# A change to a kernel

A Trainium2 kernel in Tile. Each change is traced through the code before it is run; then its result is given, and at the end why.

## The inputs

From the reference program:

~~~python
D_MODEL = 1024
BATCH = 1
SEQ = 2048
DEPTH = 1
CTX_LEN = 256
GRID_W = 64
N_MIXERS = 4
GROUP_W = D_MODEL // N_MIXERS
HEADS = 4
HEAD_V = GROUP_W // HEADS
HEAD_QK = HEAD_V // 2
N_DIR = 2
D_FF = 4 * D_MODEL
N_MOD = 6
CHUNK = 64
EPS = 1e-6
GN_EPS = 64e-5
M_INIT = -1e30
ML_SIZES = (HEADS * HEAD_QK, HEADS * HEAD_QK, GROUP_W, GROUP_W, N_DIR * HEADS, N_DIR * HEADS)
RW_DECAY_LORA = 64
RW_ICLR_LORA = 64
RW_GATE_LORA = 128
RW_DECAY_SCALE = math.exp(-0.5)
RW_SIZES = (GROUP_W, GROUP_W, GROUP_W, RW_DECAY_LORA, RW_ICLR_LORA, RW_GATE_LORA)
GLA_GATE_LORA = 16
GLA_LOGIT_NORM = 16.0
GL_SIZES = (HEADS * HEAD_QK, HEADS * HEAD_QK, GROUP_W, GLA_GATE_LORA, GROUP_W)
GD_CONV = 3
GD_SIZES = (3 * GROUP_W, GROUP_W, N_DIR * HEADS, N_DIR * HEADS)
ML_W = sum(ML_SIZES)
RW_W = sum(RW_SIZES)
GL_W = sum(GL_SIZES)
GD_W = sum(GD_SIZES)
P_IN = ML_W + RW_W + GL_W + GD_W
kernel_name = 'hybrid_mlstm_rwkv7_gla_gdn_prefix_block'
_first_inputs = setup_inputs
~~~

The reference program's inputs, by name, type and shape:

~~~text
x: float32 [1, 2048, 1024]
c: float32 [1, 1024]
ctx: float32 [1, 256, 1024]
c_ctx: float32 [1024]
ada_w: float32 [1, 1024, 6144]
ada_b: float32 [1, 6144]
norm1_w: float32 [1, 1024]
norm2_w: float32 [1, 1024]
w_in: float32 [1, 1024, 3632]
w_out: float32 [1, 1024, 1024]
ml_ig_b: float32 [1, 2, 4]
ml_fg_b: float32 [1, 2, 4]
ml_norm_w: float32 [1, 256]
rw_mu_prev: float32 [1, 1024]
rw_mu_next: float32 [1, 1024]
rw_w0: float32 [1, 2, 256]
rw_w_up: float32 [1, 2, 64, 256]
rw_a0: float32 [1, 2, 256]
rw_a_up: float32 [1, 2, 64, 256]
rw_g_up: float32 [1, 128, 256]
rw_k_k: float32 [1, 256]
rw_k_a: float32 [1, 256]
rw_r_k: float32 [1, 256]
rw_gn_w: float32 [1, 256]
rw_gn_b: float32 [1, 256]
gl_gate_up: float32 [1, 2, 16, 128]
gl_gate_b: float32 [1, 2, 128]
gl_norm_w: float32 [1, 256]
gd_conv_w: float32 [1, 3, 3, 768]
gd_a_log: float32 [1, 2, 4]
gd_dt_bias: float32 [1, 2, 4]
gd_norm_w: float32 [1, 256]
mlp_w1: float32 [1, 1024, 4096]
mlp_w2: float32 [1, 4096, 1024]
final_norm_w: float32 [1024]
~~~

## The kernel

This version passes the check below. Parts that the changes do not touch are left out, as marked.

~~~python
# ... lines 1 to 3 stand in the diff
import numpy as np
import concourse.bass as bass
import concourse.tile as tile
from concourse import mybir
F32 = mybir.dt.float32
F32R = mybir.dt.float32r
BF16 = mybir.dt.bfloat16
I32 = mybir.dt.int32
AF = mybir.ActivationFunctionType
ALU = mybir.AluOpType
AX = mybir.AxisListType
PSUM = bass.MemoryType.PSUM
DRAM = bass.MemoryType.DRAM
D = 1024
L = 2304
NCTX = 256
NCH = 36
KT = 8
# ... lines 22 to 28 left out
KEEP = [None, "R", "R", "L", "L", None]
HAVE = [(), (), ("R",), (), ("L",), ("L", "R")]
PARTS = [(0, 1), (2,), (3,), (4,), (5,)]
TM = (6, 18, 20, 24, 26)
QT = (4, 5, 9, 11, 14, 16, 22)
# ... lines 34 to 37 left out
def host_constants():
# ... lines 39 to 43 left out
    for d in range(2):
        inc, st = incl[d].astype(np.float32), strict[d].astype(np.float32)
        c[f"rwmask{d}"] = np.tile(np.concatenate([inc, st, st, inc], 1), (2, 1))
        c[f"neg{d}"] = np.tile(np.where(incl[d], 0, -1e30).astype(np.float32), (2, 1))
        c[f"inc{d}"] = np.tile(inc.astype(np.int32), (2, 1))
# ... lines 49 to 59 left out
    c["first"] = fr
# ... lines 61 to 66 left out
def _fm(v):
    return np.ascontiguousarray(v.reshape(-1, 128).T)
def host_layout(I):
    f = {k: np.asarray(v) for k, v in I.items()}
    A = {}
    A["xT"] = np.concatenate([f["ctx"][0], f["x"][0]], 0).T.reshape(KT, 128, L)
# ... lines 73 to 75 left out
    A["ada"] = np.stack([aw.reshape(KT, 128, 48, 128).transpose(2, 1, 0, 3).reshape(48, 128, 1024)[b] if by_pe(b)
                         else aw.T.reshape(48, 128, 1024)[b] for b in range(48)])
# ... lines 78 to 80 left out
    ML, RW, GL, GD = 0, 784, 1808, 2592
    p32 = np.arange(128).reshape(2, 2, 32).transpose(1, 0, 2).reshape(-1)
    seq = np.r_[0:128]
    grp = [GD + 256 + seq, GD + 384 + seq, GD + 512 + seq, GD + 640 + seq, GD + seq, GD + 128 + seq,
# ... lines 85 to 89 left out
    pairs = [np.concatenate([grp[i].reshape(2, 64), grp[i + 1].reshape(2, 64)], 1).reshape(-1) for i in TM]
    A["wp"] = np.stack([w[:, g].reshape(2, 4, 128, 256).transpose(0, 2, 1, 3).reshape(2, 128, KT, 128) for g in pairs])
    A["wg"] = np.stack([w[:, g].reshape(KT, 128, 128).transpose(1, 0, 2) for i, g in enumerate(grp)
# ... lines 93 to 106 left out
    for r, (a, b) in enumerate(CHUNKS):
        for i, k in enumerate(("ml_ig_b", "ml_fg_b", "gd_a_log", "gd_dt_bias")):
# ... lines 109 to 114 left out
    A["ggb"] = np.ascontiguousarray(f["gl_gate_b"][0][:, p32].T)
# ... lines 116 to 120 left out
    A.update({"k_" + k: v for k, v in host_constants().items()})
    A["k_inc"] = np.concatenate([A.pop("k_inc0"), A.pop("k_inc1")], 1)
    A["pack"] = np.concatenate([A.pop(k).reshape(128, -1) for k, _ in PACK], 1)
    return {k: np.ascontiguousarray(v) for k, v in A.items()}
ORDER = mybir.DependencyInfo(mybir.DependencyClass.NoSync, mybir.DependencyReason.DATA)
SL = [slice(0, 64), slice(64, 128)]
C3 = "p (c t) -> p c t"
class Bank:
    def __init__(self, t):
        self.t, self.last = t, {}
class Kern:
    def __init__(self, ctx, tc, A, out):
        self.ctx, self.tc, self.nc, self.A, self.out = ctx, tc, tc.nc, A, out
        nc = self.nc
        self.V, self.S, self.G, self.T, self.DQ = nc.vector, nc.scalar, nc.gpsimd, nc.tensor, nc.sync
    def tt(self, o, a, b, op, e=None):
        return (e or self.V).tensor_tensor(out=o, in0=a, in1=b, op=op)
    def ts(self, o, a, s1, op0, s2=None, op1=None, e=None):
        if op1 is None:
            return (e or self.V).tensor_scalar(o, a, s1, None, op0)
        return (e or self.V).tensor_scalar(o, a, s1, s2, op0, op1)
    def stt(self, o, a, s, b, op0, op1):
        return self.V.scalar_tensor_tensor(o, a, s, b, op0, op1)
# ... lines 144 to 147 left out
    def dma(self, o, i, q=None):
        return (q or self.DQ).dma_start(out=o, in_=i)
    def dmas(self, o, i, ax=1):
        for k in range(o.shape[ax]):
            ix = (slice(None),) * ax + (k,)
            self.dma(o[ix], i[ix])
    def grp(self, t, par, mms):
        for k, (o, l, r) in enumerate(mms):
            i = self.T.matmul(o, l, r, start=k == 0, stop=k == len(mms) - 1)
            if k == 0:
                p = t.last.get(par)
# ... lines 159 to 164 stand in the diff
        return Bank(pool.tile([128, 512], F32, tag=tag, name=nm, bufs=bufs))
    def mm(self, o, l, r, start=True, stop=True):
        return self.T.matmul(o, l, r, start=start, stop=stop)
    def tr(self, o, i, n=128):
        b, m = i.base_partition(), i.shape[1]
        I = self.ident[b:b + n, b:b + n]
        if m < 128:
            return self.T.matmul(o, i, I, start=True, stop=True)
        return self.T.transpose(o, i, I)
    def inv_sqrt(self, o, m, t):
        self.tt(o, m, self.mhalf[:o.shape[0], :o.shape[1]], ALU.pow, e=self.G)
# ... lines 176 to 191 left out
    def consts(self):
        A, c = self.A, self.ctx.enter_context(self.tc.tile_pool(name="const", bufs=1))
        self.cp = c
        pk = c.tile([128, sum(math.prod(x) for _, x in PACK)], F32, name="pack")
# ... lines 196 to 206 left out
        self.first = v["k_first"]
# ... lines 208 to 214 left out
        self.dma(self.rgn.rearrange("p x f d -> p (x f d)"), A["rgn"].to_broadcast([128, 512]))
# ... lines 216 to 227 left out
    def scratch(self):
# ... lines 229 to 231 left out
        def mk(n, shape):
            X[n] = dp.tile(list(shape), F32, name="x_" + n)
        for r, (t0, n) in enumerate(ROUNDS):
# ... lines 235 to 239 left out
            mk(f"rows{r}", (2, nch, 2, 2, 5, 64))
# ... lines 241 to 252 left out
    def fill(self):
# ... lines 254 to 257 left out
        for ft in range(2):
            c = 256 + 129 * ft
            for par, p in enumerate(SL):
                self.dma(X["tm"][:, :, par, c:c + 1].rearrange("c t o -> t c o"), one[p, :NCH].unsqueeze(2))
        zb = z[:, :520].unsqueeze(1).to_broadcast([128, 4, 520])
# ... lines 263 to 266 left out
    def silu_small(self, p, o, x, nm):
        mk = lambda k: p.tile(list(x.shape), F32, name=k + nm)
# ... lines 269 to 272 left out
        self.V.reciprocal(n, e)
        self.tt(o, x, n, ALU.mult)
    def phase0(self):
# ... lines 276 to 279 left out
        with self.tc.tile_pool(name="p0", bufs=1) as p:
            cr = p.tile([16, 128], F32, name="crow")
            self.dma(cr, self.A["crow"])
            self.silu_small(p, self.sc.rearrange("p j k -> p (j k)"), self.vec["cfm"].rearrange("p j k -> p (j k)"), "a")
            self.silu_small(p, cr, cr, "b")
            self.dma(self.X["sc"], cr)
# ... lines 286 to 288 left out
    def cond(self, j, tag, bufs):
        t = (self.sp if tag[:2] == "s_" else self.pp).tile([128, 1024], F32, tag=tag, name="cond", bufs=bufs)
        self.dma(t, self.X["sc"].rearrange("(j k) d -> j (k d)", j=2)[j:j + 1].to_broadcast([128, 1024]))
        return t
    def mod_pe(self, bk, b, w=None):
# ... lines 294 to 297 left out
        self.grp(bk, 0, [(bk.t[:, 2 * b:2 * b + 2], w[:, k], self.sc[:, :, k]) for k in range(KT)])
    def mod_ve(self, b, js, w=None, rest=None):
# ... lines 300 to 302 left out
        for j, c in js:
            o = w if j == js[-1][0] else rest
            self.V.scalar_tensor_tensor(o, w, 1.0, c, ALU.mult, ALU.mult, accum_out=self.modv[:, b, j:j + 1])
    def mod_bias(self, lo, hi, nj):
        m = self.modv[:, lo:hi, 0:nj]
        self.tt(m, m, self.adab[:, lo:hi].unsqueeze(2).to_broadcast([128, hi - lo, nj]), ALU.add)
    def first_mods(self):
        c = self.cp
        bk = self.bank(self.pd, "pd", "ps_mod")
        js = [(j, self.cond(j, t, 1)) for j, t in enumerate(("s_b", "s_x"))]
        bufs = [self.wst.tile([128, 1024], F32, tag=t, name="adaw", bufs=self.wb) for t in ("wst", "whi", "wlo") for _ in range(2)]
        for t in ("hh", "hl"):
# ... lines 315 to 319 left out
        for k in range(KT):
# ... lines 321 to 331 left out
            self.V.tensor_copy(m[:, :, k - 1], bk.t[:, 0:32].rearrange("p (x k j) -> p x k j", x=2, j=2)[:, :, k - 1])
            m = m[:, :, k - 1:k + 1]
            ab = self.adab[:, 0:16].rearrange("p (x k) -> p x k", x=2)[:, :, k - 1:k + 1]
            self.tt(m, m, ab.unsqueeze(3).to_broadcast([128, 2, 2, 2]), ALU.add)
# ... lines 336 to 354 left out
    def psum(self, nm, tag="pp"):
        return self.ps.tile([128, 512], F32, tag=tag, name=nm, bufs=self.pb[tag])
    def inv_rms(self, src, n, o):
# ... lines 358 to 369 left out
        for i in range(nb):
            self.mm(bk[:bs, 2 * i:2 * i + 2], o[:, bs * i:bs * i + bs], self.ones)
# ... lines 372 to 375 left out
        self.act(rb, rs[:bs, :nb].unsqueeze(2).to_broadcast([bs, nb, 128]), AF.Copy)
        pr = self.psum("ps_rb", "pc")
        for i in range(nb):
            self.rms_last = self.tr(pr[:, bs * i:bs * i + bs], rb[:, i], bs).ins.name
        self.act(o, pr[:, :n], AF.Copy)
        yield
    def tokens(self, parts):
        o, l = 0, []
        for r in parts:
            l.append((r,) + ROUNDS[r] + (o,))
# ... lines 386 to 390 left out
    def round_rms(self, parts, keep=False):
        l, w = self.tokens(parts)
        self.rbr = self.pp.tile([128, 512], F32, tag="rbr", name="rbr", bufs=1)
        def src(k):
            if keep and k >= 6:
# ... lines 396 to 399 left out
            if not keep:
                return x, x
            self.kept.append(x)
            return x, self.pp.tile([128, 512], F32, tag="a5", name="sq", bufs=4)[:, :w]
        yield from self.inv_rms(src, w, self.rbr[:, :w])
        for r, _, n, o in l:
            if r:
                self.dma(self.X[f"rbr{r}"], self.rbr[:, o:o + n])
    def make_h(self, parts):
        l, w = self.tokens(parts)
        hh = self.hp.tile([128, KT, 512], F32R, tag="hh", name="hh")
# ... lines 411 to 425 left out
        self.cols = {r: slice(o, o + n) for r, _, n, o in l}
        self.cols[None] = slice(0, w)
    def load_w(self, src, m=128, lo=None):
        w = self.wst.tile([128, KT, m], F32, tag="wst", name="w_f", bufs=self.wb)
        self.dma(w, src)
        hi = self.wst.tile([128, KT, m], F32R, tag="whi", name="w_hi", bufs=self.wb)
        self.act(hi, w, AF.Copy)
        wl = self.wst.tile([128, KT, m], F32R, tag="wlo", name="w_lo", bufs=self.wb)
        self.tt(wl, w, hi.bitcast(F32), ALU.subtract, e=lo)
        return hi, wl
    def dense(self, o, pairs, start=True, stop=True):
        n = len(pairs)
        first = None
        for k, (ah, al, bh, bl) in enumerate(pairs):
            m = self.mm(o, ah, bh, start and k == 0, False)
            first = first or m
# ... lines 442 to 444 left out
    def fm_tile(self, i, r=None, m=128):
# ... lines 446 to 450 left out
        both = r == 1 and i not in QT
        c = self.cols[None if both else r]
        hh, hl = self.hT
# ... lines 454 to 458 left out
    def tm_pair(self, i, r=None):
# ... lines 460 to 468 left out
        for o in range(0, self.cols[None].stop, 256):
            b = self.bank(self.pd, "pd", "ps_z")
            for a in range(2):
                t = slice(o + 128 * a, o + 128 * a + 128)
                mms = []
                for k in range(KT):
                    hh, hl = (h[:, k, t] for h in self.hT)
# ... lines 476 to 483 left out
        for _ in gens[-1]:
# ... lines 485 to 499 left out
        for par in range(2):
            self.tm_put(st[:, :, par], dst[:, :, 1 - par], n)
    def to_tm(self, src, dst, f0):
        nch = src.shape[1] // 64
        ps = self.psum("ps_tm")
        st = self.t2("tm")
# ... lines 506 to 524 left out
        for r, _, n, o in l:
# ... lines 526 to 547 left out
    def gd_scalars(self, r):
# ... lines 549 to 560 left out
        rows = self.gp.tile([128, 3, 64], F32, tag="gs_rows", name="gs_rows", bufs=1)
# ... lines 562 to 581 left out
        tot, st = mk("tot", 4), mk("st", 4)
        for d in range(2):
            sl = SL[d]
# ... lines 585 to 603 left out
    def col_out(self, r, d, f0, srcs):
# ... lines 605 to 607 left out
        ps = self.psum("ps_col", "pc")[:, :3 * np_].rearrange("p (k r) -> p k r", k=3)
# ... lines 609 to 611 left out
        st = self.gp.tile([128, 8, 3, 2], F32, tag="gs_cols", name="gs_cols", bufs=2)[:, :nch]
        for par, p in enumerate(SL):
            h = 2 * nch * par
            self.act(st[p], ps[p, :, h:h + 2 * nch].rearrange("p k (f c) -> p c k f", f=2), AF.Copy)
        for par, p in enumerate(SL):
# ... lines 617 to 619 left out
    def gd_conv(self, r, wi, ti):
        ps = self.fm_tile(wi, r)
# ... lines 622 to 651 left out
                self.G.tensor_copy(img[:, 0:2, 1:65], self.gcar["L"][ti].rearrange(r2, b=64))
            if "R" in HAVE[r]:
                self.G.tensor_copy(img[:, n0 + nn:n0 + nn + 2, 1:65], self.gcar["R"][ti].rearrange(r2, b=64))
# ... lines 655 to 692 left out
    def tm_tiles(self, i, chunks, dst, f0, fill, r=None):
        banks = self.tm_pair(i, r)
        st = self.t4("tm").rearrange("p (i r w) -> p i r w", r=2, w=128)
# ... lines 696 to 721 left out
        for ft in range(2):
# ... lines 723 to 730 left out
        for ft in range(2):
# ... lines 732 to 740 left out
    def rw_mix(self, r, wi, ti, own=None):
        c0, mp, mn = self.rc0[:, ti:ti + 1], self.vec["mup"][:, ti:ti + 1], self.vec["mun"][:, ti:ti + 1]
        ps = self.fm_tile(wi, r)
# ... lines 744 to 748 left out
        p0 = 64 if s0 > a else 1
# ... lines 750 to 756 left out
            self.G.tensor_copy(zb[:, 0:65], self.rcar["L"][ti])
        if "R" in HAVE[r]:
            self.G.tensor_copy(zb[:, n0 + nn:n0 + nn + 65], self.rcar["R"][ti])
# ... lines 760 to 767 left out
    def rw_round(self, r, *between):
        hasq = r > 0
# ... lines 770 to 778 left out
        for ft in range(2):
# ... lines 780 to 797 left out
    def rw_group(self, r, ft, c0, c1, k, kk, wa, rr, v, gl):
        X = self.X
        hasq = r > 0
# ... lines 801 to 808 left out
        for d in range(2):
# ... lines 810 to 843 left out
            ke = self.t2("ke").rearrange("p (a c t) -> p a c t", a=2, t=64)[:, :, :nc_]
# ... lines 845 to 849 left out
            st = self.t2("st").rearrange("p (i r x w) -> p i r x w", r=2, x=2, w=64)
# ... lines 851 to 884 left out
    def ml_round(self, r):
# ... lines 886 to 889 left out
        if r:
            q = self.t4("mq").rearrange("p (c x t) -> p c x t", x=2, t=64)[:, :nc_]
            ps = self.fm_tile(16, r)
            for x in range(2):
                self.act(q[:, :, x], ps.rearrange(C3, t=64), AF.Identity, scale=self.pairq[:, x:x + 1])
# ... lines 895 to 903 left out
    def ml_scalars(self, r):
# ... lines 905 to 916 left out
        for d in range(2):
            self.scan_add(b[SL[d]], fg[SL[d]], self.rm64, d == 1)
        self.tt(fg, fg, self.first, ALU.add)
        rv = lambda t, d: t[SL[d], ::-1] if d else t[SL[d]]
        for d in range(2):
            self.V.tensor_tensor_scan(rv(m, d), rv(fg, d), rv(ig, d), -1e30, ALU.add, ALU.max)
        self.tt(ig, b, ig, ALU.subtract)
        for k, t in enumerate((b, ig, m)):
            self.dma(X[f"msc{r}"][k], t)
        for d in range(2):
            e0 = 0 if d else 63
            for k, t in enumerate((b, m)):
                o = X[f"mce{r}"][d, k].rearrange("h c -> (h c)").unsqueeze(1)
                self.dma(o, t[64 * d:64 * d + np_, e0:e0 + 1])
    def ml_final(self, d, r):
# ... lines 932 to 938 left out
        if d in self.mcar:
            self.V.tensor_copy(me[:, 0:1], self.mcar[d])
# ... lines 941 to 943 left out
        self.V.tensor_tensor_scan(me[:, 1:nch + 1], rv(ce[:, 0]), rv(ce[:, 1]), me[:, 0:1], ALU.add, ALU.max)
        car = self.kp.tile([4, 1], F32, tag=f"mf_car{d}", name="mf_car", bufs=2)
        self.V.tensor_copy(car, me[:, nch:nch + 1])
        self.mcar[d] = car
        ot = self.gp.tile([4, 3, 8], F32, tag="mf_ot", name="mf_ot", bufs=2)[:, :, :nch]
        self.V.tensor_copy(rv(ot[:, 0]), me[:, 0:nch])
# ... lines 950 to 954 left out
        for x in range(4):
            self.dma(self.fs[d][32 * x:32 * x + 32, c0:c0 + nch], X["m_fs"][d, x:x + 1, c0:c0 + nch].to_broadcast([32, nch]))
        np_ = 4 * nch
        c2 = self.gp.tile([32, 2], F32, tag="mf_c2", name="mf_c2", bufs=2)[:np_]
        self.dma(c2.unsqueeze(2), X[f"mm0{r}"][d].rearrange("k h c -> (h c) k").unsqueeze(2))
        tl = lambda nm: self.gp.tile([32, 64], F32, tag=nm, name=nm, bufs=1)[:np_]
        bi, m, ee = (tl(x) for x in ("mf_bi", "mf_m", "mf_ee"))
        re = self.gp.tile([32, 2, 64], F32, tag="mf_re", name="mf_re", bufs=1)[:np_]
        b = tl("mf_b")
        for k, t in enumerate((b, bi, m)):
            self.dma(t, X[f"msc{r}"][k, 64 * d:64 * d + np_])
        self.stt(m, b, c2[:, 0:1], m, ALU.add, ALU.max)
        self.tt(re[:, 0], b, m, ALU.subtract)
        self.act(re[:, 1], re[:, 0], AF.Exp, bias=c2[:, 0:1])
# ... lines 969 to 971 left out
        self.row_out(r, d, 1, re[:, 0:1], 0)
        self.row_out(r, d, 4, re[:, 1:2], 0)
        self.finals.add((d, r))
        self.col_out(r, d, 326, [bi, ee, m])
    def gl_round(self, r):
        X = self.X
        t0, n = ROUNDS[r]
        cs = slice(t0 // 64, (t0 + n) // 64)
# ... lines 980 to 985 left out
        k = self.pair(r, n, "lk", "b2", self.b2)
# ... lines 987 to 990 left out
        for d in range(2):
            x, e = self.t2("lx")[:, :n], self.t2("le")[:, :n]
            ps = self.psum("ps_gg")
            self.mm(ps[:, :n], self.ggup[32:48, d], self.gz[32:48, self.cols[r]])
            self.act(x, ps[:, :n], AF.Identity, bias=self.vec["ggb"][:, d:d + 1])
# ... lines 996 to 1003 left out
            self.tt(c3(x), G3[:, :, end:end + 1].to_broadcast(bc), G3, ALU.subtract)
# ... lines 1005 to 1010 left out
            self.tt(c3(e), G3, G3[:, :, mid:mid + 1].to_broadcast(bc), ALU.subtract)
# ... lines 1012 to 1014 left out
            for h in range(0, nc_, 4):
                w = min(4, nc_ - h)
                y = self.t4("lq2").rearrange("p (c i x t) -> p c i x t", i=2, x=2, t=64)[:, :w]
                for i, u in enumerate((x, G)):
# ... lines 1019 to 1021 left out
                for i, o in enumerate((self.slot(d, 4), self.slot(d, 11))):
# ... lines 1023 to 1029 left out
    def common_pools(self):
        def pool(n, **kw):
            return self.ctx.enter_context(self.tc.tile_pool(name=n, **kw))
# ... lines 1033 to 1036 left out
    def phase_pools(self, es, n, lb, pb, *more):
        def pool(k, **kw):
            return es.enter_context(self.tc.tile_pool(name=n + k, reuse_waits="tile", **kw))
        self.lb, self.pb = lb, pb
        self.sb = {"s_b": 1, "s_x": 1, "x4": 2}
        self.ps = pool("ps", bufs=1, space=PSUM)
        self.lp, self.gp, self.pp = pool("lp", bufs=1), pool("gp", bufs=1), pool("pp", bufs=1)
        return [pool(k, bufs=1) for k in more]
    def round_pools(self, es):
        self.car, = self.phase_pools(es, "r", {"yall": 1}, {"pp": 2, "pc": 1}, "car")
        def ld(nm, shape, src):
            t = self.car.tile(shape, F32, name=nm)
# ... lines 1049 to 1056 left out
    def round_(self, i, rw_done):
# ... lines 1058 to 1063 left out
        def first(r):
# ... lines 1065 to 1068 left out
        yield from self.together([first(r) for r in parts])
        rw_done()
        yield from self.together([chain(self.ml_round(r), self.gl_round(r)) for r in parts])
        for _ in self.side:
            pass
    def out_gates(self, *parts):
        l, w = self.tokens(parts)
        self.rbr = self.pp.tile([128, 512], F32, tag="rbr", name="rbr", bufs=1)
        for r, _, n, o in l:
# ... lines 1078 to 1081 left out
    def solve(self, units, tags, fe):
        X, R = self.X, range
# ... lines 1084 to 1088 left out
        def find():
# ... lines 1090 to 1098 left out
            for j in R(31):
# ... lines 1100 to 1102 left out
                self.tt(o, bt[:, j, j + 1:32].unsqueeze(2).to_broadcast([np_, ni, nc_]),
                        xt[:, j, 0:nc_].unsqueeze(1).to_broadcast([np_, ni, nc_]), ALU.mult, e=fe)
# ... lines 1105 to 1108 left out
        prep = [lambda u=u, d=d, c0=c0: self.solve_prep(d, c0, sN[u], sv(0), sv(1)) for u, (d, c0) in enumerate(units)]
        post = [lambda u=u, d=d, c0=c0: self.solve_post(d, c0, sN[u], sD[u], sT[u], sv(0), sv(1))
                for u, (d, c0) in enumerate(units)]
        return prep, [find], post
    def solve_prep(self, d, c0, sN, A, B):
        X, R = self.X, range
# ... lines 1115 to 1121 left out
        for par in R(2):
            two = any(a <= c0 < b - 1 for a, b in CHUNKS)
            for c in ([slice(0, 2)] if two else [slice(0, 1), slice(1, 2)]):
                n = c.stop - c.start
                i = self.bg_of(c0 + c.start, d, par)[:, 0:n].rearrange("f c k t -> f (c k t)").unsqueeze(0)
                self.dma(gr[SL[par], :, c].rearrange("p f c k t -> p f (c k t)"), i.to_broadcast([64, 2, 128 * n]))
        gc = self.sp.tile([128, 12], F32, tag="gc", name="gc", bufs=2).rearrange("p (c k f) -> p c k f", c=2, k=3)
        for par in R(2):
            self.dma(gc[SL[par]].rearrange("p c k f -> p c (k f)"), X["tm"][c0:c0 + 2, :, 1 - par, self.td[d] + 320:self.td[d] + 326].rearrange("c t w -> t c w"))
        row = lambda k: gr[:, :, :, k].rearrange("p f c t -> p c f t")
        nt = B[:, 512:1024].rearrange("p (m c f t) -> p m c f t", m=2, c=2, f=2)
        ps = self.bank(self.qa, "yy", "ps_n", 1).t.rearrange("p (m c f t) -> p m c f t", m=2, c=2, f=2)
        for c in R(2):
            for f in R(2):
# ... lines 1136 to 1141 stand in the diff
        col = lambda k: gc[:, :, k].unsqueeze(3).to_broadcast(bc)
        a, b = (row(1), col(1)) if d == 0 else (col(1), row(1))
        self.tt(dd, a, b, ALU.subtract)
        self.ts(dd, dd, 0.0, ALU.min)
        self.act(dd, dd, AF.Exp)
        self.tt(dd, dd, row(0) if d == 0 else col(2), ALU.mult)
        self.tt(nt[:, 1], dd, ps[:, 1], ALU.mult)
        n3 = nt.rearrange("p m c f t -> p (m c f) t")
        for par in R(2):
            self.dma(sN[par, :, :4096].rearrange("c (j i) -> j c i", i=64), n3[SL[par]])
    def solve_post(self, d, c0, sN, sD, sT, A, B):
        X, R = self.X, range
        v = lambda t: t[:, :4096].rearrange("c (j i) -> j c i", i=64)
        T = A[:, 0:512].rearrange("p (c i) -> p c i", i=64)
        st, sx = (sT, sD) if d == 0 else (sD, sT)
        xb, nb = (A[:, x:x + 256].rearrange("p (c i) -> p c i", i=32) for x in (512, 768))
        z = B[:, :256].rearrange("p (c i) -> p c i", i=32)
        h = [slice(0, 32), slice(32, 64)]
        up = lambda par, x: slice(64 * (1 - par) + 32 * x, 64 * (1 - par) + 32 * x + 32)
        for par in R(2):
            self.dma(T[SL[1 - par]], v(st[par]))
            self.dma(xb[up(par, d)], v(sx[par])[h[d], :, h[d]])
# ... lines 1164 to 1179 stand in the diff
        self.solved.add((d, c0 // 2))
    def scan_pools(self):
        tc = self.tc
        def pool(n, **kw):
            return self.ctx.enter_context(tc.tile_pool(name=n, **kw))
        self.kp, self.wp = pool("kp", bufs=1), pool("wp", bufs=1)
        self.qa = pool("qa", bufs=1, space=PSUM)
        self.rwm, self.neg = ([self.vec[f"k_{k}{d}"] for d in range(2)] for k in ("rwmask", "neg"))
        t = self.kp.tile([128, 128], I32, name="inc")
        self.dma(t, self.A["k_inc"])
        self.inc = [t[:, 0:64], t[:, 64:128]]
# ... lines 1191 to 1193 left out
        for d in range(2):
            bufs = []
            for i in range(2):
                t = self.kp.tile([128, 2, 64], F32, name=f"glS{d}{i}")
                self.G.memset(t, 0.0)
                bufs.append(t)
            self.glS.append(bufs)
# ... lines 1201 to 1206 left out
    def lt(self, nm, shape, bufs=None):
        return self.lp.tile([128] + shape, F32, tag=nm, name=nm, bufs=bufs or self.lb.get(nm, self.lb.get("", 2)))
    def wt(self, nm, shape, bufs=None):
        return self.wp.tile([128] + shape, F32, tag=nm, name=nm, bufs=bufs or 2)
    def by_half(self, t, src):
        self.dma(t, src.rearrange("t h w -> h t w"))
    def group(self, d, c0):
        X, R, sl = self.X, range, SL
        assert (d, c0 // 2) in self.solved and all((d, r) in self.finals for r, (a, n) in enumerate(ROUNDS) if a <= 64 * c0 < a + n)
        s = self.ngr[d]
        self.ngr[d] += 1
        hasq = c0 >= 4
        other = sl[::-1]
        st = self.state[d]
        L = self.lt("L", [2, 10, 64])
        lo, w = (0, 6) if hasq else (1, 2)
        for par in R(2):
            o = self.slot(d, 7 + lo)
            self.dma(L[sl[par], par, lo:lo + w], X["fm"][sl[par], c0, o:o + w])
        for par in R(2):
            self.dma(st[other[par], par, 128:514], X["tm"][c0, :, 1 - par, 0:386])
        kc = self.lt("kc", [14, 64])
        ka, cfm = (kc[:, 7:14], kc[:, 0:7]) if d else (kc[:, 0:7], kc[:, 7:14])
        if hasq:
            o = 13 if d else 6
            self.dma(kc, X["fm"][:, c0, o:o + 14])
        else:
            o = self.slot(d, 0)
            self.dma(ka[:, :4], X["fm"][:, c0, o:o + 4])
# ... lines 1236 to 1238 left out
        i = X[f"rows{r}"][d, i].rearrange("h f k t -> h (f k t)").unsqueeze(1)
        self.dma(rw.rearrange("p f k t -> p (f k t)"), i.to_broadcast([2, 64, 640]))
        X64 = self.lt("t64", [2, 2, 64])
        i = X["t64"][d, c0 // 2].rearrange("p (m c w) -> p m c w", m=2, c=2)
        self.dma(X64.rearrange("p m f t -> p m (f t)"), i[:, :, c0 % 2])
# ... lines 1244 to 1248 left out
        if hasq:
            self.met.add(c0)
        f2, g2 = sl, [slice(128, 192), slice(192, 256)]
        s3 = "p (f d) -> p f d"
        gv, gk, mk = tms[:, 0:128], tms[:, 128:256], tms[:, 256:320]
        re, lk = tmd[:, 0:256].rearrange("p (f x d) -> p f x d", x=2, f=2), tmd[:, 256:320]
        gc, mc = (tmd[:, x:x + 6].rearrange("p (k f) -> p k f", k=3) for x in (320, 326))
        gr = lambda k: rw[:, :, k]
        cr = lambda ft: slice(128 + 64 * ft, 192 + 64 * ft)
        cl = lambda ft: slice(256 + 64 * ft, 320 + 64 * ft)
        cm = lambda ft: slice(384 + 65 * ft, 449 + 65 * ft)
        b = self.bank(self.qa, "att", "ps_att", 1).t
        rk = b[:, 0:256].rearrange("p (a t) -> p a t", t=64)
# ... lines 1262 to 1273 stand in the diff
        for par in R(2):
            q = other[par]
            self.tt(L[q, par, x], rk[q, x], m3[q, x], ALU.mult)
        if hasq:
            ara = self.wt("ara", [2, 64])
            self.tt(ara, ra, m3[:, 0:1].to_broadcast([128, 2, 64]), ALU.mult)
        bc = lambda t, k, w=64: t[:, k].unsqueeze(2).to_broadcast([128, 2, w])
        v3 = lambda t: t.rearrange(s3, f=2)
        ng = self.neg[d].unsqueeze(1).to_broadcast([128, 2, 64])
        if hasq:
            ga = self.wt("ga", [2, 64])
# ... lines 1285 to 1287 left out
            for par in R(2):
                q = other[par]
                self.tt(L[q, par, 6:8], ga[q], pk[q], ALU.mult)
        kw = self.wt("kw", [2, 64])
        self.tt(kw, cfm[:, 0:2], gr(2), ALU.mult)
        if hasq:
            for par in R(2):
                p = sl[par]
                k2 = "p (k f) t -> p k f t"
                self.tt(L[p, par, 6:10].rearrange(k2, k=2), cfm[p, 2:6].rearrange(k2, k=2), rw[p, :, 3:5].rearrange("p f k t -> p k f t"),
                        ALU.mult)
        vb, ke, mke = self.wt("vb", [128]), self.wt("ke", [128]), self.wt("mke", [64])
        self.tt(v3(vb), v3(gv), bc(gc, 2), ALU.mult)
        self.tt(v3(ke), v3(gk), bc(gc, 0), ALU.mult)
        self.tt(v3(mke), v3(mk), bc(mc, 1, 32), ALU.mult)
        if hasq:
            md = self.wt("md", [2, 64])
            self.tt(md, gr(1), bc(mc, 0), ALU.subtract)
            self.tt(md, md, ng, ALU.add)
            self.act(md, md, AF.Exp)
            b = self.bank(self.qa, "att", "ps_ml", 1).t
            pm, ps = (b[:, x:x + 128].rearrange("p (f t) -> p f t", f=2) for x in (0, 128))
            for par in R(2):
                self.mm(pm[other[par]], cfm[sl[par], 6], cfm[sl[par], 4:6])
            for par in R(2):
# ... lines 1313 to 1368 stand in the diff
            p = sl[par]
            for x, eg in ((0, rw[p, :, 3, e:e + 1]), (128, self.reg[p, d, :, c0:c0 + 1])):
                y = slice(x, x + 128)
                self.tt(v3(new[p, par, y]), v3(st[p, par, y]), eg.to_broadcast([64, 2, 64]), ALU.mult, e=self.G)
        for par in R(2):
            p = sl[par]
            o = new[p, par, 0:256]
            self.tt(o, o, b.t[p, 0:256], ALU.add)
            for x, y, w, f in ((384, 256, 65, self.fs[d]), (256, 321, 64, self.leg[:, d])):
                tw = lambda t: t.unsqueeze(1).to_broadcast([64, 2, w])
                self.stt(new[p, par, x:x + 2 * w].rearrange(s3, f=2), tw(st[p, par, x:x + w]), f[p, c0:c0 + 1], tw(b.t[p, y:y + w]),
                         ALU.mult, ALU.add)
        if not hasq:
            return
        yall = self.lt("yall", [GC, 4, 128])
        if second:
            gat = self.lt("gat", [GC, 1152])
            self.by_half(gat[:, 0], X["gat"][c0])
# ... lines 1387 to 1404 stand in the diff
                self.act(dn, b.t[:, 0:130:129], AF.Abs)
                self.tt(dn, dn, mc[:, 2], ALU.max)
                self.V.reciprocal(dn, dn)
                self.tt(y, v3(b.t[:, 1:129]), dn.unsqueeze(2).to_broadcast([128, 2, 64]), ALU.mult)
                if second:
                    self.tt(y, y, v3(yp[:, 0, 0]), ALU.add, e=self.G)
            else:
                y = yall[:, 0, 1:4].rearrange("p m f -> p (m f)")
                if second:
                    self.tt(y, b.t[:, 0:384], yp[:, 0, 1:4].rearrange("p m f -> p (m f)"), ALU.add)
                else:
# ... lines 1416 to 1428 left out
    def finish(self, yall, gat):
# ... lines 1430 to 1437 left out
        self.V.reduce_sum(s1, yr, axis=AX.X)
        self.stt(yr, s1.unsqueeze(3).to_broadcast([128, GC, 2, 64]), -1.0 / 64, yr, ALU.mult, ALU.add)
        self.act(sq, y, AF.Square)
        self.V.reduce_sum(ss, sq, axis=AX.X)
# ... lines 1442 to 1444 left out
        self.tt(y, y, rs.unsqueeze(2).to_broadcast(bc), ALU.mult)
# ... lines 1446 to 1454 left out
    def tails(self, blocks):
        A, X, R = self.A, self.X, range
        TB, FG = 512, 4
# ... lines 1458 to 1461 left out
        def up(f0, h, fin=iter(())):
            aa = []
            for f in R(f0, f0 + FG):
                w = self.load_w(A["w1"][f], 128, self.G if f % 2 else None)
                p = ps5("ps_f")
                self.dense(p, [(w[0][:, k], w[1][:, k], h[0][:, k], h[1][:, k]) for k in R(KT)])
                ah = self.pp.tile([128, TB], F32R, tag="ah", name="ah", bufs=FG + 1)
                al = self.pp.tile([128, TB], F32R, tag="al", name="al", bufs=FG + 1)
                r = self.t2("relu")
                self.act(r, p, AF.Relu)
                self.tt(r, r, r, ALU.mult)
                self.act(ah, r, AF.Copy)
                self.tt(al, r, ah.bitcast(F32), ALU.subtract)
                aa.append((ah, al))
                for _ in R(2):
                    next(fin, None)
                yield
            return aa
        def down(f0, aa, x1, qs=R(4), rms=None):
            for q in qs:
                w = self.load_w(A["w2"][f0 // FG, q], 128, self.G if q % 2 else None)
                ps = [ps5("ps_a") for _ in R(2)]
                for x, i in ((0, R(3)), (1, R(2)), (0, R(3, 4)), (1, R(2, 4))):
                    m = self.dense(ps[x], [(w[0][:, 2 * k + x], w[1][:, 2 * k + x]) + aa[k] for k in i], i[0] == 0, i[-1] == FG - 1)
                    if rms and q == 3 and x == 1 and i[0] == 0:
                        self.tc.add_manual_dep(m.ins, rms, ORDER, reason="the next block's norm first")
                for x, p in enumerate(ps):
# ... lines 1489 to 1491 left out
        def final(tok, x1):
# ... lines 1493 to 1495 left out
            for x in R(4):
                for k in R(2 * x, 2 * x + 2):
                    self.stt(x1[:, k], x1[:, k], self.vec["fnw"][:, k:k + 1], rbr, ALU.mult, ALU.mult)
                for t, n, o in tok:
                    k = slice(2 * x, 2 * x + 2)
                    self.dma(out[:, k, t - NCTX:t - NCTX + n], x1[:, k, o:o + n])
        prev = None
        fin = iter(())
        for parts in blocks:
            cs = [c for a, n in parts for c in R(a, a + n)]
            tok = [(64 * a, 64 * n, 64 * sum(m for _, m in parts[:i])) for i, (a, n) in enumerate(parts)]
            assert all(c in self.done for c in cs)
# ... lines 1508 to 1510 left out
            if prev:
                yield from down(32 - FG, *prev[1:], R(1))
            hh = self.hp.tile([128, KT, TB], F32R, tag="hh", name="h2h")
            hl = self.hp.tile([128, KT, TB], F32R, tag="hl", name="h2l")
            for m in R(4):
                y = self.pp.tile([128, 8, 128], F32, tag="mix", name="mixT", bufs=2)
                for t, n, o in tok:
                    k = slice(o // 64, (o + n) // 64)
# ... lines 1519 to 1521 left out
                if m == 3:
                    self.act(o(hh), v, AF.Copy)
                    self.tt(o(hl), v, o(hh).bitcast(F32), ALU.subtract, e=self.G)
                    continue
                for x in R(2):
                    nw = self.vec["nw"][:, m, x:x + 1]
                    self.act(o(hh)[:, x], v[:, x], AF.Copy, scale=nw)
                    self.stt(o(hl)[:, x], v[:, x], nw, o(hh)[:, x].bitcast(F32), ALU.mult, ALU.subtract)
            yield
            if prev:
                yield from down(32 - FG, *prev[1:], R(1, 1))
            for c in R(KT):
                w = self.load_w(A["wout"][c], 128, self.G if c % 2 else None)
                p = ps5("ps_o")
                self.dense(p, [(w[0][:, k], w[1][:, k], hh[:, k], hl[:, k]) for k in R(KT)])
# ... lines 1537 to 1539 left out
            for _ in self.inv_rms(lambda k: (x1[:, k], self.t2("sq")), TB, rbr):
                pass
            for k in R(KT):
# ... lines 1543 to 1545 left out
                self.act(hh[:, k], h, AF.Identity, bias=b)
                self.stt(hl[:, k], h, b, hh[:, k].bitcast(F32), ALU.add, ALU.subtract)
            if prev:
                yield from down(32 - FG, *prev[1:], R(1, 4), self.rms_last)
                fin = final(prev[0], prev[2])
            for f0 in R(0, 32, FG):
                aa = yield from up(f0, (hh, hl), fin)
                if f0 + FG < 32:
                    yield from down(f0, aa, x1)
            prev = tok, aa, x1
        yield from down(32 - FG, *prev[1:])
        yield from final(prev[0], prev[2])
def interleave(gen, queue, steps, n, lo=0.0, hi=1.0, extra=()):
    done, i = 0, -1
    for i, _ in enumerate(gen):
# ... lines 1561 to 1566 left out
        f = (i + 1 - lo * n) / ((hi - lo) * n)
# ... lines 1568 to 1573 left out
def body(ctx, tc, A, out):
# ... lines 1575 to 1592 left out
    def solves(*us, beside=False):
        ss = [K.solve(u, ("x4", "x4") if beside and i % 2 else ("s_b", "s_x"), K.V if beside else K.G) for i, u in enumerate(us)]
        wait = [None] * 5
        for i, (prep, find, post) in enumerate(ss):
# ... lines 1597 to 1603 left out
    with ExitStack() as both:
        K.sp = both.enter_context(tc.tile_pool(name="sp", bufs=1))
        with ExitStack() as es:
            K.round_pools(es)
            for _ in K.round_rms(PARTS[0], True):
# ... lines 1609 to 1644 left out
def kernel(**inputs):
    import concourse.bacc as _bacc
    from concourse.bass_utils import run_bass_kernel_spmd as _run
    arrays = host_layout(inputs)
    nc = _bacc.Bacc("TRN2", target_bir_lowering=False, num_devices=1)
    A = {n: nc.dram_tensor(n, a.shape, mybir.dt.from_np(a.dtype), kind="ExternalInput").ap() for n, a in arrays.items()}
# ... lines 1651 to 1656 left out
~~~

## The check

Each version is built for the chip and then run in the instruction-level simulator with its race detector on. The run must end, and the outputs must be finite and agree with the reference within bounds. A version can fail by a data race, a semaphore race, a deadlock, NaN or inf, wrong values, a read of memory that it has not written, or a refusal by the build. The simulator fills memory that was never written with NaN and refuses most reads of bytes that still belong to an earlier tile. Tile gives a tile its slot at its first write; tiles of one tag take their slots in the order in which the code first writes them, while other ready work may be reordered; a deadlock over slots is found when the kernel is built.

## Change 1, to the kernel above

~~~diff
--- before.py
+++ after.py
@@ -1,3 +1,4 @@
+import collections
 import math
 from contextlib import ExitStack
 from itertools import chain
@@ -159,6 +160,18 @@
                 if p is not None:
                     self.tc.add_manual_dep(i.ins, p, ORDER, reason="one sum at a time in a bank")
         t.last[par] = i.ins.name
+    def weave(self, t, mms):
+        qs = [range(o.base_partition() // 32, (o.base_partition() + o.shape[0]) // 32) for o, _, _ in mms]
+        left = collections.Counter(q for r in qs for q in r)
+        for (o, l, r), quarters in zip(mms, qs):
+            for q in quarters:
+                left[q] -= 1
+            prev = {t.last[q] for q in quarters if q in t.last}
+            assert not prev or all(q in t.last for q in quarters)
+            i = self.T.matmul(o, l, r, start=not prev, stop=not any(left[q] for q in quarters), skip_group_check=True)
+            for p in prev:
+                self.tc.add_manual_dep(i.ins, p, ORDER, reason="the first product of the bank's rows first")
+            t.last.update({q: i.ins.name for q in quarters})
     def bank(self, pool, tag, nm, bufs=None):
         if bufs is None:
             return Bank(pool.tile([128, 512], F32, tag=tag, name=nm))
@@ -1136,6 +1149,7 @@
                 for p in SL:
                     lr = (ab[p, c, x] for x in ((f, 2 + f) if d == 0 else (2 + f, f)))
                     self.mm(ps[p, 0, c, f], *lr)
+                for p in SL:
                     self.mm(ps[p, 1, c, f], gk[p, c, f], gk[p, c, f])
         self.act(nt[:, 0], ps[:, 0], AF.Copy, scale=-1.0)
         bc = [128, 2, 2, 64]
@@ -1164,16 +1178,19 @@
             self.dma(nb[up(par, 0)], v(sN[par])[h[0], :, h[1]])
         ps = self.bank(self.qa, "yy", "ps_s", 1).t.rearrange("p (x c i) -> p x c i", x=2, i=32)
         p1, p2 = ps[:, 0], ps[:, 1]
-        for par in R(2):
-            lo, hi = up(par, 0), up(par, 1)
-            for c in R(8):
+        lh = [(up(par, 0), up(par, 1)) for par in R(2)]
+        for c in R(8):
+            for lo, hi in lh:
                 self.mm(p1[hi, c], nb[lo, c], xb[lo, c] if d == 0 else T[lo, c, h[0]])
+        for lo, hi in lh:
             self.act(z[hi], p1[hi], AF.Copy)
-            for c in R(8):
+        for c in R(8):
+            for lo, hi in lh:
                 if d == 0:
                     self.mm(p2[lo, c], z[hi, c], T[hi, c, h[1]])
                 else:
                     self.mm(p2[hi, c], xb[hi, c], z[hi, c])
+        for lo, hi in lh:
             o = lo if d == 0 else hi
             self.act(T[o, :, h[1 - d]], p2[o], AF.Copy, scale=-1.0)
         self.dma(X["t64"][d, c0 // 2], T.rearrange("p c i -> p (c i)"))
@@ -1262,12 +1279,14 @@
         ra, pk = (b[:, x:x + 128].rearrange("p (f t) -> p f t", f=2) for x in (256, 384))
         lo, w = (0, 2) if hasq else (1, 1)
         for ft in R(2):
-            for par in R(2):
-                p, q = sl[par], other[par]
-                x, n = (2 * ft, 2) if hasq else (1 + ft, 1)
-                self.mm(rk[q, x:x + n], ka[p, 3 * ft], L[p, par, x:x + n])
-                if hasq:
-                    self.mm(ra[q, ft], ka[p, 1 + ft], L[p, par, 3 * ft])
+            x, n = (2 * ft, 2) if hasq else (1 + ft, 1)
+            both = [(p, q, L[p, par]) for par, (p, q) in enumerate(zip(sl, other))]
+            for p, q, l in both:
+                self.mm(rk[q, x:x + n], ka[p, 3 * ft], l[:, x:x + n])
+            if hasq:
+                for p, q, l in both:
+                    self.mm(ra[q, ft], ka[p, 1 + ft], l[:, 3 * ft])
+                for p, q, l in both:
                     self.mm(pk[q, ft], cfm[p, ft], cfm[p, 2 + ft])
         m3 = self.rwm[d].rearrange("p (a t) -> p a t", t=64)
         x = slice(0, 4) if hasq else slice(1, 3)
@@ -1313,56 +1332,41 @@
                 q = other[par]
                 self.tt(L[q, par, 8:10], md[q], pm[q], ALU.mult)
             lS = self.glS[d][s % 2]
-            h = [slice(0, 32), slice(32, 64)]
             for par in R(2):
-                for jh in R(2):
-                    p0 = 64 * (1 - par) + 32 * jh
-                    full = jh == d
-                    i0 = 0 if full else 32 * jh
-                    i1 = 64 if full else 32 * jh + 32
-                    self.mm(ps[p0:p0 + 32, :, i0:i1], ka[sl[par], 6, 32 * jh:32 * jh + 32], ka[sl[par], 4:6, i0:i1])
-            def keep(p, hh):
-                m = self.inc[d][p, hh].unsqueeze(1).to_broadcast([p.stop - p.start, 2, 32])
-                self.V.copy_predicated(lS[p, :, hh], m, ps[p, :, hh])
-            keep(slice(0, 128), h[1 - d])
-            for par in R(2):
-                keep(slice(64 * par + 32 * d, 64 * par + 32 * d + 32), h[d])
+                self.mm(ps[other[par]], ka[sl[par], 6], ka[sl[par], 4:6])
+            m = self.inc[d].unsqueeze(1).to_broadcast([128, 2, 64])
+            self.V.copy_predicated(lS, m, ps)
             for par in R(2):
                 q = other[par]
                 self.G.tensor_copy(L[q, par, 4:6], lS[q])
         def chb(nm):
             return self.bank(self.qa, "ch", nm, 1)
         b = chb("ps_R")
-        for ft in R(2):
-            for par in R(2):
-                p, q = sl[par], other[par]
-                self.grp(b, 1 - par, [(b.t[q, f2[ft]], L[:, par, 1 + ft], st[:, par, cr(ft)])])
-                self.grp(b, 1 - par, [(b.t[q, g2[ft]], kw[p, ft], st[p, par, f2[ft]])])
+        fp = [(ft, par, sl[par], other[par]) for ft in R(2) for par in R(2)]
+        self.weave(b, [(b.t[q, f2[ft]], L[:, par, 1 + ft], st[:, par, cr(ft)]) for ft, par, p, q in fp]
+                   + [(b.t[q, g2[ft]], kw[p, ft], st[p, par, f2[ft]]) for ft, par, p, q in fp])
         rR, gR = self.wt("rR", [128]), self.wt("gR", [128])
         self.act(rR, b.t[:, 0:128], AF.Copy)
         self.tt(gR, vb, b.t[:, 128:256], ALU.add)
         b = chb("ps_U")
-        for ft in R(2):
-            for par in R(2):
-                p, q = sl[par], other[par]
-                self.mm(b.t[q, f2[ft]], X64[q, 0, ft], rR[q, f2[ft]])
-                self.mm(b.t[q, g2[ft]], X64[q, 1, ft], gR[q, f2[ft]])
+        for m, o, r in ((0, f2, rR), (1, g2, gR)):
+            for ft, par, p, q in fp:
+                self.mm(b.t[q, o[ft]], X64[q, m, ft], r[q, f2[ft]])
         U = self.wt("U", [128])
         self.act(U, b.t[:, 0:128], AF.Copy)
         for par in R(2):
             q = other[par]
             self.V.tensor_copy(st[q, par, 0:128], b.t[q, 128:256])
         b = chb("ps_S")
-        for par in R(2):
-            p, t = sl[par], other[par]
-            for ft in R(2):
-                q = slice(64 * par + 32 * ft, 64 * par + 32 * ft + 32)
-                self.grp(b, par, [(b.t[q, 256:321], mke[t, 32 * ft:32 * ft + 32], st[t, par, cm(ft)])])
-                self.grp(b, par, [(b.t[q, 321:385], lk[t, 32 * ft:32 * ft + 32], st[t, par, cl(ft)])])
-            for ft in R(2):
-                o = b.t[p, cr(ft)]
-                self.grp(b, par, [(o, re[t, ft, ft], st[t, par, cr(ft)]), (o, re[t, ft, 1 - ft], U[t, f2[ft]])])
-                self.grp(b, par, [(b.t[p, f2[ft]], ke[t, f2[ft]], st[t, par, f2[ft]])])
+        q = lambda par, ft: slice(64 * par + 32 * ft, 64 * par + 32 * ft + 32)
+        fh = lambda ft: slice(32 * ft, 32 * ft + 32)
+        mms = []
+        for x, w, k, c in ((256, 65, mke, cm), (321, 64, lk, cl)):
+            mms += [(b.t[q(par, ft), x:x + w], k[t, fh(ft)], st[t, par, c(ft)]) for ft, par, p, t in fp]
+        mms += [(b.t[p, f2[ft]], ke[t, f2[ft]], st[t, par, f2[ft]]) for ft, par, p, t in fp]
+        mms += [(b.t[p, cr(ft)], re[t, ft, ft], st[t, par, cr(ft)]) for ft, par, p, t in fp]
+        mms += [(b.t[p, cr(ft)], re[t, ft, 1 - ft], U[t, f2[ft]]) for ft, par, p, t in fp]
+        self.weave(b, mms)
         new = self.state[d] = self.state_tile()
         e = 0 if d else 63
         for par in R(2):
@@ -1387,18 +1391,16 @@
             yp, gat = gat[:, :, 0:512].rearrange("p c (m f) -> p c m f", m=4), gat[:, :, 512:]
         for ms in ("m", "lgr"):
             b = self.bank(self.qa, "yy", "ps_y" + ms, 1)
+            first, then = [], []
             for mi, mm in enumerate(ms):
                 w = 65 if mm == "m" else 64
                 y4 = b.t[:, 128 * mi:128 * mi + 2 * w].rearrange("p (f w) -> p f w", f=2)
-                for ft in R(2):
-                    for par in R(2):
-                        p, q = sl[par], other[par]
-                        o = y4[q, ft]
-                        x, c = {"m": (8 + ft, cm(ft)), "l": (4 + ft, cl(ft)), "g": (6 + ft, f2[ft]), "r": (3 * ft, cr(ft))}[mm]
-                        l = [(o, L[:, par, x], st[:, par, c])]
-                        if mm == "r":
-                            l.append((o, ara[q, ft], U[q, f2[ft]]))
-                        self.grp(b, 1 - par, l)
+                for ft, par, p, q in fp:
+                    x, c = {"m": (8 + ft, cm(ft)), "l": (4 + ft, cl(ft)), "g": (6 + ft, f2[ft]), "r": (3 * ft, cr(ft))}[mm]
+                    first.append((y4[q, ft], L[:, par, x], st[:, par, c]))
+                    if mm == "r":
+                        then.append((y4[q, ft], ara[q, ft], U[q, f2[ft]]))
+            self.weave(b, first + then)
             if ms == "m":
                 y = v3(yall[:, 0, 0])
                 dn = self.wt("dn", [2])
~~~

### Trace

1. Inventory, in diff order.
- Import of `collections`.
- New method `weave(t, mms)`: matmuls into one bank, with `start`/`stop` decided per 32-partition quadrant and ordering edges kept in `t.last`.
- `solve_prep`: the loop over `p` is split in two, bank "yy", name ps_n.
- `solve_post`: the `par` and `c` loops are exchanged, bank "yy", name ps_s; z and T are touched.
- `group`, bank "att", ps_att: rk, ra and pk products are regrouped.
- `group`, ps_ml: the triangular ps products become one full product per `par`, and three predicated copies become one over `lS`.
- `group`, bank "ch": ps_R and ps_S go through `weave`; ps_U is reordered.
- `group`, bank "yy": ps_ym and ps_ylgr go through `weave`.
No tag, buffer count or tile shape changes.

2. `weave` alone. `qs` uses `o.base_partition() // 32`; `base_partition()` is already called in `tr`. For o on partitions 64..127 the range is (2, 4); for `q(1, 0)`, partitions 64..95, it is (2, 3). `left` counts the remaining writers of each quadrant, so `stop` falls on the last. `t.last` begins empty because `Bank.__init__` sets `{}`. Keys are quadrants here and `par` in `grp`: could one Bank mix them? ps_R, ps_S and each ps_y come from fresh `self.bank` or `chb` calls and now see only `weave`. No mixing. The edge runs from each matmul to the last name in each quadrant, so it is a chain per quadrant, always pointing to an earlier instruction and hence acyclic. Whether the builder takes `skip_group_check` is shown by no printed line; nothing printed contradicts it.

3. Does one `start` per quadrant give right sums? The Trainium skill's PSUM page says a starting matmul clears the written bits of the whole 2 KiB bank over the quadrants it writes, and that a later non-starting matmul overwrites where the bit is clear and adds where it is set.
ps_R, in `fp` order (ft, par): (0,0) writes partitions 64..127, columns 0..63, start true. (0,1) writes 0..63, columns 0..63, start true. (1,0) writes 64..127, columns 64..127: prev exists, start false, bits clear, overwrite. The kw products use columns 128..191 and 192..255, again clear. Eight outputs, all disjoint; nothing is added by mistake.

4. ps_S. The first four matmuls are `mke` into columns 256..320: (0,0) quadrant 0, (0,1) quadrant 2, (1,0) quadrant 1, (1,1) quadrant 3. All start true, so all four quadrants are cleared before any 64-row output. The `lk` products take columns 321..384, clear. `ke` on `b.t[p, f2[ft]]` covers quadrants {0,1} or {2,3}, and both keys exist, so the `assert` holds. `re[t, ft, ft]` takes columns 128..191 or 192..255, clear, overwriting. `re[t, ft, 1 - ft]` times U lands on the same columns with bits set and adds, which is the old two-term sum. Does any start come after a partial sum? No: only the first four start. Columns read afterwards, 0:256, 256:321 and 321:385, are all written.

5. ps_y. "m": w = 65, columns 0..64 and 65..129, four matmuls, starts on the first two; `b.t[:, 0:130:129]` reads columns 0 and 129, both written. "lgr": columns 0..383, three mixers; "l" ft 0 starts, the rest overwrite. `then` holds only "r" terms, `ara[q, ft]` with `U[q, f2[ft]]`, into columns 256.. and 320.., after the matching L products and chained behind them. Sum unchanged.

6. Row tiles in one bank and quadrant: the skill's PSUM page warns of collisions between different row tiles of one tiling mode there. ps_S: every operand uses rows t for outputs on p, so one row half per output half. ps_att: rows p into q throughout. ps_U: rows q into q. In ps_R a quadrant sees 128-row products and then the 64-row `kw[p]`, which is not two row tiles of one mode; the old loop already put these back to back per quadrant. ps_y "r" goes from 128 rows to rows q, likewise. Alternating `par` pairs hit different quadrants, which the page gives as the unit of conflict. No new pairing appears.

7. solve_prep: `ps[p, 0, c, f]` and `ps[p, 1, c, f]` are separate columns, each a single-shot start/stop. A later start clears bits, not data. Harmless.

8. solve_post. par 0: lo 64..95, hi 96..127; par 1: lo 0..31, hi 32..63. c = 0: p1[96..127, 0] from rows 64..95, then p1[32..63, 0] from rows 0..31; the same for c = 3 and c = 7. Then `z[hi]` for both. For d = 0, p2[lo] comes from `z[hi]` and `T[hi]`; for d = 1, p2[hi] comes from `xb[hi]` and `z[hi]`. With d = 1, quadrant hi is written from rows lo and then from rows hi: is that the forbidden pair? The p2 matmul needs `z[hi]`, which ScalarE produces by reading the finished p1[hi], so the two never overlap. While ScalarE reads p1[32..63], p2 for par 0 writes 96..127 (or 64..95): a different quadrant, and Tile also serialises same-bank pairs of two engines. The write `T[o, :, h[1 - d]]` touches T[lo, :, h[1]] for d = 0 while the products read T[hi, :, h[1]] and T[lo, :, h[0]]: disjoint. For d = 1 p2 reads no T at all.

9. ps_att. `both` pairs (p, q, L[p, par]); `l[:, x:x + n]` is the old `L[p, par, x:x+n]`. With hasq false, x = 1 + ft, n = 1, and slots 1 and 2 are the loaded ones. pk remains under `if hasq`. Same products, same destinations.

10. ps_ml is the real arithmetic change. `self.mm(ps[other[par]], ka[sl[par], 6], ka[sl[par], 4:6])` gives [64, 2, 64], 128 columns at 128..255 of the bank; pm occupies 0..127. Both are fully written, so the predicated copy reads no unwritten PSUM. The old code skipped one 32 by 32 block: d = 0, j 32..63, i 0..31. Would the new copy admit it? `m = self.inc[d]` is an inclusive causal mask; its definition is in omitted lines, but its names and the old code's omission of that block agree that it is 0 there, and the old full diagonal blocks relied on its in-block zeros. `lS` is zeroed in `scan_pools` and keeps zero there.

11. Could that block overflow? It multiplies finite factors centred on `mid`; the exponent is a sum of up to 64 log gates that the inputs divide by `GLA_LOGIT_NORM` = 16. Passing e^88 would need a mean raw log gate below -22. Such data is implausible, and a masked value is not copied. One PSUM input, with mask and destination in SBUF starting at partition 0: legal.

12. Names in `group`. `h` is removed, and no printed later line of `group` uses it. `q` becomes a lambda and is rebound by the `for ft, par, p, q in fp` loops; between the `mms` lists and the next such loop, only `p` is used. `r` is rebound to gR in the ps_U loop; its round use, `rows{r}`, comes earlier. `w`, `k`, `c` and `m` are rebound, and the later `tw` takes its own loop's `w`. Lines 1416 to 1428 are left out, so a use of `r` or `h` there cannot be excluded.

13. ps_U: m = 0 gives `X64[q, 0, ft]` with rR into f2, m = 1 gives `X64[q, 1, ft]` with gR into g2, read as `r[q, f2[ft]]`. These match the old pairs. Slots: "ch", "att" and "yy" keep one buffer and the same order of first writes, so no new slot cycle.

14. Weighing. No fault was found. The riskiest new access is the full ps block under the mask, closed by `self.V.copy_predicated(lS, m, ps)` over the full causal mask; next comes the single start per quadrant in ps_S, closed by `start=not prev` with the four mke products first. The remaining doubt is the `skip_group_check` keyword and the unseen tail of `group`. The forecast is a pass.

Verdict before the run: it passes the check (chance of passing: 86 in 100).

### Result

The version was refused by the build.

~~~text
AssertionError: Base partition must be 0, 32, or 64, got 96
  line 1572, in interleave: steps[done]()
  line 1586, in <lambda>: return [lambda c=c: K.group(d, c) for c in cs]
  line 1369, in group: self.weave(b, mms)
  line 164, in weave: qs = [range(o.base_partition() // 32, (o.base_partition() + o.shape[0]) // 32) for o, _, _ in mms]
~~~

## Trying a fix

The message comes from `base_partition()`, called by the new `weave` in its `qs` line (164). It accepts an output base of 0, 32 or 64 and got 96. The call is line 1369, `self.weave(b, mms)` for ps_S. There `q(par, ft)` starts at `64 * par + 32 * ft`, so the fourth mke entry, par 1 and ft 1, covers partitions 96 to 127; its lk twin does too. The old `grp` issued the same output slices but never asked for their base. ps_R passed first because its outputs start at 0 or 64. A repair must supply `weave` with the quadrants without that query. Every caller knows its row slice, so each entry can carry it; the ps_y entries need it as well. Moving the outputs off 96 would change the layout that later reads expect.

~~~diff
--- before.py
+++ after.py
@@ -162,7 +162,7 @@
         t.last[par] = i.ins.name
     def weave(self, t, mms):
-        qs = [range(o.base_partition() // 32, (o.base_partition() + o.shape[0]) // 32) for o, _, _ in mms]
+        qs = [range(rows.start // 32, rows.stop // 32) for rows, _, _, _ in mms]
         left = collections.Counter(q for r in qs for q in r)
-        for (o, l, r), quarters in zip(mms, qs):
+        for (_, o, l, r), quarters in zip(mms, qs):
             for q in quarters:
                 left[q] -= 1
@@ -1344,6 +1344,6 @@
         b = chb("ps_R")
         fp = [(ft, par, sl[par], other[par]) for ft in R(2) for par in R(2)]
-        self.weave(b, [(b.t[q, f2[ft]], L[:, par, 1 + ft], st[:, par, cr(ft)]) for ft, par, p, q in fp]
-                   + [(b.t[q, g2[ft]], kw[p, ft], st[p, par, f2[ft]]) for ft, par, p, q in fp])
+        self.weave(b, [(q, b.t[q, f2[ft]], L[:, par, 1 + ft], st[:, par, cr(ft)]) for ft, par, p, q in fp]
+                   + [(q, b.t[q, g2[ft]], kw[p, ft], st[p, par, f2[ft]]) for ft, par, p, q in fp])
         rR, gR = self.wt("rR", [128]), self.wt("gR", [128])
         self.act(rR, b.t[:, 0:128], AF.Copy)
@@ -1363,8 +1363,8 @@
         mms = []
         for x, w, k, c in ((256, 65, mke, cm), (321, 64, lk, cl)):
-            mms += [(b.t[q(par, ft), x:x + w], k[t, fh(ft)], st[t, par, c(ft)]) for ft, par, p, t in fp]
-        mms += [(b.t[p, f2[ft]], ke[t, f2[ft]], st[t, par, f2[ft]]) for ft, par, p, t in fp]
-        mms += [(b.t[p, cr(ft)], re[t, ft, ft], st[t, par, cr(ft)]) for ft, par, p, t in fp]
-        mms += [(b.t[p, cr(ft)], re[t, ft, 1 - ft], U[t, f2[ft]]) for ft, par, p, t in fp]
+            mms += [(q(par, ft), b.t[q(par, ft), x:x + w], k[t, fh(ft)], st[t, par, c(ft)]) for ft, par, p, t in fp]
+        mms += [(p, b.t[p, f2[ft]], ke[t, f2[ft]], st[t, par, f2[ft]]) for ft, par, p, t in fp]
+        mms += [(p, b.t[p, cr(ft)], re[t, ft, ft], st[t, par, cr(ft)]) for ft, par, p, t in fp]
+        mms += [(p, b.t[p, cr(ft)], re[t, ft, 1 - ft], U[t, f2[ft]]) for ft, par, p, t in fp]
         self.weave(b, mms)
         new = self.state[d] = self.state_tile()
@@ -1398,7 +1398,7 @@
                 for ft, par, p, q in fp:
                     x, c = {"m": (8 + ft, cm(ft)), "l": (4 + ft, cl(ft)), "g": (6 + ft, f2[ft]), "r": (3 * ft, cr(ft))}[mm]
-                    first.append((y4[q, ft], L[:, par, x], st[:, par, c]))
+                    first.append((q, y4[q, ft], L[:, par, x], st[:, par, c]))
                     if mm == "r":
-                        then.append((y4[q, ft], ara[q, ft], U[q, f2[ft]]))
+                        then.append((q, y4[q, ft], ara[q, ft], U[q, f2[ft]]))
             self.weave(b, first + then)
             if ms == "m":
~~~

The quadrants now come from `rows.start` and `rows.stop`, so 96 to 128 gives quadrant 3 and nothing queries the base. The products and their order stay the same. All three `weave` callers pass four-item entries. ps_R already went through `weave`, so its keywords are accepted. What remains is hidden behind the refusal: names rebound in `group` and used in its unseen tail, the simulator's view of one start per quadrant, and the full ps_ml block. A pass is likely. Chance of passing: 84 in 100.

The patched version produced NaN or inf.

~~~text
NonfiniteError: ps_ml_6567 has 89 nonfinite elements, 0.543212890625%
~~~

### A second try, on top of the first

The first try cured its fault: the build passes and the run now reaches one that the refusal hid. 89 is 0.543212890625% of 16384, which is 128 by 128: the view `ps` that `self.V.copy_predicated(lS, m, ps)` reads whole. Both `self.mm(ps[other[par]], ...)` products write all of it, so nothing there is unwritten fill. What is new is the block that the old loop skipped, j 32 to 63 with i 0 to 31 for d = 0 and its mirror for d = 1. There the decay factors likely multiply in the growing direction and overflow, which step 11 raised and dismissed. The mask guards `lS`, not the read. A repair can avoid both forming and reading that block, so the triangular products and three predicated copies return, with `par` innermost as elsewhere in the change.

~~~diff
--- before.py
+++ after.py
@@ -1333,8 +1333,16 @@
                 self.tt(L[q, par, 8:10], md[q], pm[q], ALU.mult)
             lS = self.glS[d][s % 2]
+            h = [slice(0, 32), slice(32, 64)]
+            for jh in R(2):
+                i0, i1 = (0, 64) if jh == d else (32 * jh, 32 * jh + 32)
+                for par in R(2):
+                    p0 = 64 * (1 - par) + 32 * jh
+                    self.mm(ps[p0:p0 + 32, :, i0:i1], ka[sl[par], 6, 32 * jh:32 * jh + 32], ka[sl[par], 4:6, i0:i1])
+            def keep(p, hh):
+                m = self.inc[d][p, hh].unsqueeze(1).to_broadcast([p.stop - p.start, 2, 32])
+                self.V.copy_predicated(lS[p, :, hh], m, ps[p, :, hh])
+            keep(slice(0, 128), h[1 - d])
             for par in R(2):
-                self.mm(ps[other[par]], ka[sl[par], 6], ka[sl[par], 4:6])
-            m = self.inc[d].unsqueeze(1).to_broadcast([128, 2, 64])
-            self.V.copy_predicated(lS, m, ps)
+                keep(slice(64 * par + 32 * d, 64 * par + 32 * d + 32), h[d])
             for par in R(2):
                 q = other[par]
~~~

Each of the four products writes its own quadrant, and the copies read exactly the written columns, as in the version that passed; the unsafe block stays zero in `lS`. Only the issue order of the four differs, and they share no quadrant. The run had stopped inside the simulation, so wrong values or a race from the woven ps_R, ps_S and ps_y sums could still show. The traced sums are unchanged, so a pass is likely. Chance of passing: 88 in 100.

The patched version passed the check.

The run confirms both repairs for the check (not run on a chip). Four explicit-row products and three predicated copies replace the two full ps_ml products and the single copy, so that part of the change is given up; `weave` stays. That the decay factors overflow rests on left-out lines, as the try's "likely" admits. Putting `par` innermost there was not tested alone.

## Why change 1 failed

Two rules decide the case. The first, from the build's message, limits `base_partition()`, not the matmul: the tensor engine page lists 96 as a legal column-tile start, and the patched version still emits that output. `grp` protected the old lines because it keyed its edges by `par`.

The second is that the check refuses nonfinite values in the PSUM view that `copy_predicated` takes as data, also where the mask is 0 and nothing is copied. The old loop protected the kernel because it formed and read only the blocks that the causal mask can admit.

On a chip. The build refuses this version, so no program exists and nothing reaches a chip.

The trace in hindsight. Step 2 went wrong first. It closed the new call with "`base_partition()` is already called in `tr`". That showed only that the method exists, not that it accepts every start. It then tried partitions 64..127 and `q(1, 0)`, and left out `q(1, 1)`. Step 4 did reach that operand, "(1,1) quadrant 3", but did not take its start back to the line that computes `qs`. No printed line of the kernel shows the limit, but a start that the old path never queried deserved to be named as a risk.

Step 11 asked the right second question and closed it too lightly. "Such data is implausible" rests on an estimate with the gate lines left out, and "a masked value is not copied" covers the destination, while the check also looks at what the copy reads. Step 10 had seen that the old code skipped this block, a reason to ask whether the values it would form stay finite.

Step 14, "No fault was found", falls with both. It did rank the full ps block as the riskiest access, but took the mask to close it. The PSUM sums of steps 3 to 5 hold in the patched version, which keeps all three `weave` orders. Step 8 has a slip without effect: for d = 0 the products read no T[lo, :, h[0]], because p1 then takes `xb[lo, c]`; that read belongs to d = 1.

To carry over. When a helper starts to derive quadrants from `base_partition()`, list the start partition of every operand that it queries and check each against what that method accepts: it refuses 96, although a matmul output may start there. When a masked copy replaces blocks that were skipped, ask whether the newly formed values stay finite: the mask protects the destination, not the read that the check inspects.
